# A change to a kernel

A Trainium2 kernel in Tile. Each change is traced through the code before it is run; then its result is given, and at the end why.

## The inputs

From the reference program:

~~~python
D_MODEL = 1024
BATCH = 1
SEQ = 256
DEPTH = 2
GRID_W = 64
CTX_LEN = 256
N_MIXERS = 4
Q_BLOCK = 128
ROPE_THETA = 10000.0
NORM_EPS = 1e-6
CONV_WIDTH = 31
CONV_PAD = CONV_WIDTH // 2
GQA_HEADS = 16
GQA_KV_HEADS = 4
GQA_GROUP = GQA_HEADS // GQA_KV_HEADS
GQA_HEAD_DIM = D_MODEL // GQA_HEADS
POOL_WINDOWS = (2, 4, 8, 16)
POOL_GROUP = D_MODEL // len(POOL_WINDOWS)
MLA_HEADS = 16
MLA_NOPE = 64
MLA_ROPE = 32
MLA_V = 64
MLA_QK = MLA_NOPE + MLA_ROPE
MLA_Q_LORA = 768
MLA_KV_LORA = 256
D_FF = 4 * D_MODEL
N_CONV = (DEPTH + 3) // N_MIXERS
N_GQA = (DEPTH + 2) // N_MIXERS
N_POOL = (DEPTH + 1) // N_MIXERS
N_MLA = DEPTH // N_MIXERS
MEM_LEN = 256
EPS = 1e-6
N_NORMS = 8
D_FF_2 = 2816
RW_HEADS = 8
RW_HEAD_DIM = 64
RW_WIDTH = RW_HEADS * RW_HEAD_DIM
RW_DECAY_RANK = 64
RW_AAA_RANK = 64
RW_GATE_RANK = 128
RW_LN_EPS = 64e-5
RW_SIZES = (RW_WIDTH, RW_WIDTH, RW_WIDTH, RW_DECAY_RANK, RW_AAA_RANK, RW_GATE_RANK)
RT_HEADS = 4
RT_KEY_DIM = 128
RT_VAL_DIM = 128
def setup_inputs(seed=0):
    out = dict(first_inputs(seed))
    for name, value in second_inputs(seed + 1).items():
        if name != "x":
            out[name + "_2"] = value
    return out
def setup_inputs(seed=0):
    import zlib
    import numpy as np
    out = dict(_drawn_inputs(seed))
    spreads = {}
    factors = {'conv_b_dw': 3.282,
     'conv_ln_b': 5.32,
     'gqa_q_norm': 8.0,
     'gqa_k_norm': 8.0,
     'rw_ln_g_2': 4.845,
     'rw_ln_b_2': 4.373,
     'rt_gn_g_2': 3.887,
     'rt_gn_b_2': 3.958,
     'dsa_q_norm_g_2': 6.167,
     'dsa_kv_norm_g_2': 8.0,
     'sc_conv_b_2': 48.675}
    for name, (base, spread) in spreads.items():
        noise = np.random.default_rng([zlib.crc32(name.encode()), seed]).standard_normal(out[name].shape)
        drawn = base * np.exp(spread * noise) if base else spread * noise
        out[name] = __import__('jax').numpy.asarray(drawn.astype(out[name].dtype))
    for name, factor in factors.items():
        out[name] = (out[name] * factor).astype(out[name].dtype)
    return out
~~~

## The kernel

This version passes the check below. Parts that the changes do not touch are left out, as marked.

~~~python
from contextlib import ExitStack
import numpy as np
import concourse.bass as bass
import concourse.tile as tile
from concourse import mybir
from concourse._compat import with_exitstack
F32 = mybir.dt.float32
F32R = mybir.dt.float32r
I32 = mybir.dt.int32
AF = mybir.ActivationFunctionType
ALU = mybir.AluOpType
AX = mybir.AxisListType
PSUM = bass.MemoryType.PSUM
P = 128
# ... lines 15 to 21 stand in the diff
STORE_C = (56, 36)
PE_TAPS = 5
COLS = {}
def _col(name, n):
    COLS[name] = (sum(v[1] for v in COLS.values()), n)
for _n, _c in (
    ("c", 16), ("b_mod", 96), ("norm1_g", 16), ("norm2_g", 16), ("norm_g", 128), ("mem_g", 8),
    ("dw", 31 * 8), ("b_dw", 8), ("ln_g", 8), ("ln_b", 8), ("gq", 1), ("gk", 1),
    ("mu", 14), ("w0", 4), ("a0", 4), ("k_k", 4), ("k_a", 4), ("r_k", 4), ("rln_g", 4), ("rln_b", 4),
    ("gn_g", 4), ("gn_b", 4), ("dq", 2), ("dkv", 1), ("scw", 12), ("scb", 4),
):
# ... lines 33 to 39 stand in the diff
        s.tc, s.nc, s.I, s.out, s.ctx = tc, tc.nc, I, out, ctx
        e = ctx.enter_context
        s.cst = e(tc.tile_pool(name="cst", bufs=1))
# ... lines 43 to 49 stand in the diff
        s.cols = s.cst.tile([P, NCOL], F32, name="cols")
        nc.sync.dma_start(s.cols, I["cols"])
        s.cA = s.cst.tile([P, 256], F32, name="cA")
        nc.sync.dma_start(s.cA, I["cA"])
        s.ident = s.cA[:, 0:128]
        s.bones = s.cA[:, 128:256]
# ... lines 56 to 58 left out
    def col(s, name, i=0, n=1):
        o = COLS[name][0]
        return s.cols[:, o + i:o + i + n]
    def u(s, name, dt=F32):
        return s.up.tile([P, T], dt, name=name, tag="u")
    def w(s, name, dt=F32):
        return s.wp.tile([P, 512], dt, name=name, tag="w")
    def t(s, name, n=T):
        return s.u(name)[:, :n] if n <= T else s.w(name)[:, :n]
    def pair(s, name, wide=False):
        if not wide:
            return s.u(name, F32R), s.u(name, F32R)
        a = s.w(name, F32R).rearrange("p (j t) -> p j t", j=2)
        return a[:, 0], a[:, 1]
    def store(s, sizes):
        c = ExitStack()
# ... lines 75 to 89 stand in the diff
        s.nc.scalar.copy(h, x)
        s.tt(l, x, h.bitcast(F32), ALU.subtract)
    def later_load(s, dst, src):
        with s.tc.issue_after(s.last.ins):
            s.nc.sync.dma_start(dst, src)
    def tr(s, out, a):
        s.nc.tensor.transpose(out, a, s.ident[:a.shape[0], :a.shape[0]])
    def plan(s):
        jobs = lambda name, ms, K=8: [(name, m, k0) for m in ms for k0 in range(0, K, 8)]
        tok = lambda name, ms: [(name, m, h) for m in ms for h in range(2)]
# ... lines 100 to 128 left out
    def request(s, key):
        nc = s.nc
        name, i, k0 = key
        raw = s.raw.tile([P, 1024], F32, name="raw")
        a = s.kvd if name == "kvd" else s.I[name]
        src = a[i, k0] if len(a.shape) == 4 else a[i][:, P * k0:min(P * k0 + 1024, a.shape[2])]
        n = src.shape[1]
        s.last = nc.sync.dma_start(raw[:, :n], src)
# ... lines 137 to 143 stand in the diff
        i = s.used
        assert s.todo[i] == key, (s.todo[i], key)
        s.used += 1
        while s.asked < min(len(s.todo), i + 1 + AHEAD):
# ... lines 148 to 150 left out
    def keep(s, *key):
        raw = s.weight(*key)
# ... lines 153 to 160 left out
        nc.tensor.matmul(ps, ah, bh, start=start, stop=False)
        nc.tensor.matmul(ps, ah, bl, start=False, stop=False)
        nc.tensor.matmul(ps, al, bh, start=False, stop=stop)
    def acc_ps(s, n=512):
        return s.acc.tile([P, 512], F32, name="accp", tag="accp")[:, :n]
    def mps(s, n=512):
        return s.mp.tile([P, 512], F32, name="mpp", tag="mpp")[:, :n]
    def linear(s, jobs, X, n, evac, kmaj=0, cols=P):
        K = len(X)
        jobs = list(jobs)
        groups = ([jobs[:kmaj]] if kmaj else []) + [[j] for j in jobs[kmaj:]]
        for g in groups:
            ps = [s.acc_ps(n) for _ in g]
            for k0 in range(0, K, 8):
                kt = min(8, K - k0)
                ws = [s.weight(name, i, k0) for name, i in g]
                for k in range(k0, k0 + kt):
                    for p, (h, l) in zip(ps, ws):
                        w = slice((k - k0) * P, (k - k0) * P + P)
                        s.mm3(p, h[:, w], l[:, w], X[k][0], X[k][1], k == 0, k == K - 1)
            for p, (name, i) in zip(ps, g):
                evac(i, p)
    def linear_tok(s, jobs, X, toks, evac):
        for name, i in jobs:
            hl = [s.weight(name, i, k0) for k0 in (0, 1)]
            for t in range(toks):
                ps = s.acc_ps(T)
                tok = slice(t * P, t * P + P)
                for k in range(8):
                    w = slice(k % 4 * T, k % 4 * T + T)
# ... lines 191 to 206 stand in the diff
        nt = n // P
        q = len(parts)
        ps = s.mps(nt * q * P)
        pv = ps.rearrange("p (t q f) -> p t q f", t=nt, q=q)
        for j, a in enumerate(parts):
            for i in range(nt):
                s.tr(pv[:, i, j], a[:, i * P:(i + 1) * P])
        ss = s.sm.tile([P, nt], F32, name="ss")
        s.nc.vector.tensor_reduce(ss, ps.rearrange("p (t f) -> p t f", t=nt), AX.X, ALU.add)
        v = s.sm.tile([P, nt], F32, name="nv")
        s.ts(v, ss, 1.0 / div, eps, ALU.mult, ALU.add)
        return s.rsqrt(v, [P, nt])
    def bcast(s, y, n, mul=None):
# ... lines 220 to 227 left out
        ps = s.mps(n)
# ... lines 229 to 235 left out
        ps = s.mps(nt * P)
# ... lines 237 to 242 left out
        ps = s.mps(n)
# ... lines 244 to 246 left out
    class SqSum:
        def __init__(q, s, n, total=KT, apart=True):
            q.s, q.n, q.i, q.total, q.apart, q.acc, q.last = s, n, 0, total, apart, None, None
        def add(q, *xs):
            s = q.s
            sq = s.t("sq", q.n)
            w = q.n // len(xs)
            for v, x in enumerate(xs):
                s.act(sq[:, v * w:v * w + w], x, AF.Square)
            q.i += 1
            if q.acc is None:
                q.acc = sq
            elif q.i == q.total and q.apart:
                q.last = sq
            else:
                a = s.t("sqa", q.n)
                s.tt(a, q.acc, sq, ALU.add)
                q.acc = a
        def parts(q):
            return [q.acc] + ([q.last] if q.last is not None else [])
    def rms(s, x, n=T, eps=1e-6):
        q = s.SqSum(s, n, apart=n <= T)
        for k in range(KT):
# ... lines 270 to 283 stand in the diff
        s.act(s.csil[:, :, 0:2], s.col("c", 0, 16).rearrange("p (v k) -> p k v", v=2), AF.Silu)
        s.mod = [s.cst.tile([P, 48, 2], F32, name=f"mod{i}") for i in range(2)]
    def mod_chunk(s, layer, c):
        nc = s.nc
        ps = s.mps(T)
        for h in range(2):
            raw = s.weight("w_mod", layer * 24 + c, h)
            for j in range(4):
                nc.tensor.matmul(ps[32 * j:32 * j + 32], s.csil[:, 4 * h + j, :], raw[:, j * T:j * T + T],
# ... lines 293 to 295 left out
        pt = s.mps(T)
# ... lines 297 to 307 left out
    def norm_mod(s, layer, gain, shift_part, nv, joint=True):
# ... lines 309 to 311 left out
        X = [[] for _ in range(nv)]
# ... lines 313 to 324 left out
    def split_new(s, x, n, wide=False):
# ... lines 326 to 338 left out
    def mlp(s, layer, X, nv, after=None):
        n = nv * T
        for q in range(4):
            H = [None] * 8
            def ev(m, ps):
                r = s.t("nm", n)
                s.act(r, ps, AF.Relu)
                s.tt(r, r, r, ALU.mult)
                H[m % 8] = s.split_new(r, n, True)
                if after is not None:
                    after(m)
# ... lines 350 to 381 left out
    def conv_layer(s, fill):
        nc = s.nc
        with s.tc.tile_pool(name="cu", bufs=2) as cu:
            g1 = s.mod_gain(0, 1, "norm1_g")
            X = s.norm_mod(0, g1, 0, 2)
# ... lines 387 to 434 left out
    def softmax(s, sp, n, scale, scale_ap=None):
# ... lines 436 to 444 left out
        sm = s.sm.tile([P, 1], F32, name="sme")
        s.act(e, sp, AF.Exp, scale=scale if scale_ap is None else scale_ap, bias=nb, accum_out=sm)
        ri = s.sm.tile([P, 1], F32, name="ri")
        nc.vector.reciprocal(ri, sm)
        s.ts(e, e, ri, None, ALU.mult)
        return e
    def probs_T(s, pr, n, ph, pl, tok):
        nk = n // P
        pt = s.mps(n)
        for j in range(nk):
            s.tr(pt[:, j * P:(j + 1) * P], pr[:, j * P:(j + 1) * P])
        pv = pt.rearrange("p (k q) -> p k q", k=nk)
        for j in range(0, nk, 2):
            w = min(2, nk - j)
# ... lines 459 to 478 stand in the diff
        a = s.u("ra")
        s.tt(a, f, rope[:, 0:T], ALU.mult)
# ... lines 481 to 483 left out
    def gqa_layer(s):
# ... lines 485 to 488 left out
        X, XC = s.norm_mod(1, gain, 0, 2, joint=False)
        with s.tc.tile_pool(name="gqa", bufs=1) as gp:
# ... lines 491 to 507 left out
            for t in range(4):
                x = (X, XC)[t // 2]
                ps = s.acc_ps(T)
                tok = slice(t % 2 * P, t % 2 * P + P)
# ... lines 512 to 550 left out
            def head(m, a):
# ... lines 552 to 554 left out
                for qt in range(2):
                    tok = slice(qt * P, qt * P + P)
# ... lines 557 to 561 left out
                for qt in range(2):
                    tok = slice(qt * P, qt * P + P)
# ... lines 564 to 568 left out
                for t in range(4):
                    f = slice(kt * P, kt * P + P)
# ... lines 571 to 573 left out
            def work():
                for m in range(8):
                    if m % 2 == 0:
                        s.linear([("w_qkv", m), ("w_qkv", m + 1)], X, T, evq)
                    for a in range(2):
# ... lines 579 to 608 stand in the diff
            a = s.u("ga")
            s.tt(a, ps, r, ALU.mult)
            sg[m] = s.u("gb")
            s.act(sg[m], a, AF.Silu)
        def evu(m, ps):
            a = s.u("gu")
            s.tt(a, ps, r, ALU.mult)
            s.tt(a, a, sg.pop(m), ALU.mult)
            H[m] = s.split_new(a, T, m < 12)
# ... lines 618 to 628 stand in the diff
        def evq(m, ps):
            Q[m] = s.split_new(ps, T)
        s.linear([(f"xa_wq{l}", m) for m in range(4)], X, T, evq, kmaj=3)
        KV = s.keep("kvd", l, 0) + s.keep("kvd", l, 1)
        def head(m):
            sps = []
            for qt in range(2):
                tok = slice(qt * P, qt * P + P)
                sp = s.mps(T)
                kh, kl = KV[m // 2]
                ks = slice(m % 2 * T, m % 2 * T + T)
                s.mm3(sp, Q[m][0][:, tok], Q[m][1][:, tok], kh[:, ks], kl[:, ks], True, True)
                sps.append(sp)
            yield
            ph, pl = s.probs_tiles(1)
            for qt in range(2):
                tok = slice(qt * P, qt * P + P)
                pr = s.softmax(sps[qt], T, None, sc[:, qt:qt + 1])
                s.probs_T(pr, T, ph, pl, tok)
            yield
            po = s.acc_ps(T)
            for t in range(2):
                vh, vl = KV[2 + t]
                e = slice(m * P, m * P + P)
# ... lines 653 to 661 stand in the diff
        mu = s.sm.tile(sh, F32, name="gmu")
        nc.vector.tensor_reduce(mu, o, AX.X, ALU.add)
        mm = s.sm.tile(sh, F32, name="gmm")
        s.ts(mm, mu, 1.0 / hd, None, ALU.mult)
        s.tt(o, o, mm.unsqueeze(2).to_broadcast([P, nh, hd]), ALU.subtract)
        sq = s.t("gsq", nh * hd).rearrange("p (h f) -> p h f", h=nh)
        s.act(sq, o, AF.Square)
        va = s.sm.tile(sh, F32, name="gva")
        nc.vector.tensor_reduce(va, sq, AX.X, ALU.add)
        v2 = s.sm.tile(sh, F32, name="gv2")
# ... lines 672 to 744 stand in the diff
        rmask = rm[:, 0:T]
        tri = rm[:, T:2 * T]
        lev = [s.w("lev") for _ in range(2)]
        s.later_load(lev[0], s.I["cW"][:, 512:1024])
        s.later_load(lev[1][:, 0:384], s.I["cW"][:, 1024:1408])
        sh = [None] * 14
# ... lines 751 to 758 stand in the diff
            p = pring[m % 3]
            s.tt(p[:, 1:T + 1], ps, r, ALU.mult)
            d = s.u("ga")
            s.tt(d, p[:, 0:T], p[:, 1:T + 1], ALU.subtract)
            sh[m] = s.u("rsh")
            s.stt(sh[m], d, s.col("mu", m), p[:, 1:T + 1], ALU.mult, ALU.add)
        s.linear([("ev_in", 12), ("ev_in", 13)], X, T, ev, kmaj=2)
# ... lines 766 to 771 left out
        ld, am, gt = [], [], []
# ... lines 773 to 789 left out
        s.linear([("ev_in", m) for m in EV_ORDER], X, T, ev)
        kk = []
        st = s.sm.tile([P, 4, 2, 2], F32, name="kst")
        for m in range(4):
            a = s.u("kk")
            s.ts(a, sh[4 + m], s.col("k_k", m), None, ALU.mult)
            s.head_sums(a, T, st[:, m])
            kk.append(a)
        v = s.sm.tile([P, 16], F32, name="kv_")
        s.ts(v, st.rearrange("p m t h -> p (m t h)"), 1e-24, None, ALU.max)
# ... lines 800 to 808 stand in the diff
            s.ts(a1, am[m], s.col("k_a", m), 1.0, ALU.mult, ALU.add)
            s.tt(kt, a1, sh[4 + m], ALU.mult)
            bq = s.u("gb")
            s.stt(bq, sh[m], s.col("r_k", m), kt, ALU.mult, ALU.mult)
            bps = s.mps(T)
            nc.tensor.matmul(bps, s.bones, bq, start=True, stop=True)
            bon = s.u("bon")
            s.tt(bon, bps, sh[8 + m], ALU.mult)
            rw["bon"].append(bon)
# ... lines 818 to 827 left out
            s.tt(cm, cc, ld[m], ALU.subtract)
# ... lines 829 to 831 left out
            s.act(en, cc, AF.Exp, scale=-1.0)
            s.act(cm, cm, AF.Exp)
            dex = s.sm.tile([P, 1], F32, name="dex")
            s.act(dex, dsum, AF.Exp)
            rw["dex"].append(dex)
# ... lines 837 to 843 stand in the diff
            f1 = s.u("fu1")
            nc.gpsimd.tensor_copy(f1, fu[:, 1].rearrange("p j q -> p (j q)"))
            rw["fu"].append(f1)
            bt = s.u("bt")
            s.stt(bt, am[m], 1.0, kk[m], ALU.add, ALU.mult)
# ... lines 849 to 854 stand in the diff
            tm = s.w("tm")
            nc.scalar.copy(tm, tp)
            pf = s.mps(P)
            nc.tensor.matmul(pf, tm[:, 384:512], tm[:, 0:P], start=True, stop=True)
# ... lines 859 to 884 stand in the diff
                nc.scalar.copy(y0[:, tok], pn[:, P:T])
# ... lines 886 to 895 stand in the diff
        q4 = "p (g q) -> p g q"
        def masked(g, i):
            t, mp = g
            ml = op.tile([P, 4, P], F32, name="ml")
            for j in range(2):
                s.tt(ml[:, 2 * j:2 * j + 2], rw["mg"][2 * mp + j, t][:, :, 0:P],
                     lv(i).unsqueeze(1).to_broadcast([P, 2, P]), ALU.mult)
            return ml
        def flip(xt):
            px = s.mps(512).rearrange(q4, g=4)
# ... lines 906 to 910 left out
        XT, XX = {}, {}
        for g in groups:
            xt = s.w("xt").rearrange(q4, g=4)
            s.tt(xt, masked(g, 0), s.ident.unsqueeze(1).to_broadcast([P, 4, P]), ALU.add)
            XT[g], XX[g] = xt, flip(xt)
        def step(g, i):
            ml = masked(g, i)
            pa = s.mps(512).rearrange(q4, g=4)
            for j in range(4):
                nc.tensor.matmul(pa[:, j], ml[:, j], XX[g][:, j], start=True, stop=True)
            ya = s.w("xy").rearrange(q4, g=4)
            nc.scalar.copy(ya, pa)
            yield
            pb = s.mps(512).rearrange(q4, g=4)
            for j in range(4):
                nc.tensor.matmul(pb[:, j], ya[:, j], XT[g][:, j], start=True, stop=True)
            xt = s.w("xt").rearrange(q4, g=4)
            s.tt(xt, XT[g], pb, ALU.add)
            XT[g] = xt
# ... lines 930 to 989 stand in the diff
            ki = s.u("ki")
            def ev(m, ps):
                if m == 3:
                    s.tt(ki[:72], ps[:72], r[:72], ALU.mult)
                else:
                    s.tt(cq[m], ps, r, ALU.mult)
            s.linear([("od_in", m) for m in range(4)], X, T, ev, kmaj=3)
            wqi = s.keep("dsa", 1, 0)
            wuq = s.keep("dsa", 0, 0)
            q = s.SqSum(s, T, total=2)
# ... lines 1000 to 1013 left out
            pt = s.mps(T)
# ... lines 1015 to 1030 left out
            for m in range(4):
# ... lines 1032 to 1036 left out
                for a in range(2):
                    hd = 2 * m + a
                    for t in range(2):
                        tok = slice(t * P, t * P + P)
# ... lines 1041 to 1049 left out
            NEG, TAKEN = -1.0e38, -3.0e38
            for t in range(2):
                n = (t + 1) * P
                wk = s.u("wk")
                nc.gpsimd.affine_select(wk[:, :n], scr[:, t, :n], pattern=[[-1, n]], compare_op=ALU.is_ge,
                                        fill=NEG, base=t * P, channel_multiplier=1)
# ... lines 1056 to 1103 left out
            def head(hd):
                lh, ll = LQ[hd]
                sms = []
                for t in range(2):
                    n = (t + 1) * P
                    tok = slice(t * P, t * P + P)
# ... lines 1110 to 1114 left out
                for t in range(2):
                    n = (t + 1) * P
                    tok = slice(t * P, t * P + P)
                    sm = s.u("dsm")
# ... lines 1119 to 1125 left out
                OL[hd] = s.split_new(po, T)
                if hd % 2 == 0:
                    return
                yield
                m = hd // 2
                py = s.acc_ps(T)
                for a in range(2):
                    w = slice((2 * m + a) % 4 * P, (2 * m + a) % 4 * P + P)
                    vh, vl = wuv[(2 * m + a) // 4]
# ... lines 1135 to 1143 stand in the diff
    def program(s, upto=None):
        nc = s.nc
        dp = s.ctx.enter_context(s.tc.tile_pool(name="kvd", bufs=1, space=bass.MemoryType.DRAM))
        s.kvd = dp.tile([2, 2, P, 1024], F32, name="kvd")
        xp = s.cst.tile([P, KT, T], F32, name="x")
        s.x = [xp[:, k] for k in range(KT)]
        s.mod_setup()
        with s.tc.tile_pool(name="xc", bufs=1) as cp:
            xc = cp.tile([P, KT, T], F32, name="xc")
            s.xs = [s.x, [xc[:, k] for k in range(KT)]]
            with s.store(STORE_A):
# ... lines 1155 to 1165 left out
                def fill(j):
# ... lines 1167 to 1172 left out
                X = s.norm_mod(0, g, 3, 2)
# ... lines 1174 to 1178 left out
                if upto == "L0_ff":
                    return s.finish(s.x)
            with s.store(STORE_B):
                s.gqa_layer()
                if upto == "L1_mix":
                    return s.finish(s.x)
                g = s.mod_gain(1, 4, "norm2_g")
                X = s.norm_mod(1, g, 3, 1)
                s.mlp(1, X, 1)
# ... lines 1188 to 1199 stand in the diff
    Stack(ctx, tc, I, out).program(upto)
def _consts():
    f = np.float32
# ... lines 1203 to 1206 left out
    C, S = np.zeros((64, T), f), np.zeros((64, T), f)
    for half, ids in enumerate((pos // 64, pos % 64)):
# ... lines 1209 to 1215 left out
    C = np.tile(np.cos(ang), (2, 1))
    S = np.concatenate([-np.sin(ang), np.sin(ang)], 0)
# ... lines 1218 to 1223 left out
    tri = np.concatenate([-(s_ < t_).astype(f), (s_ <= t_).astype(f)], 1)
    lev = [((s_ // (2 * b) == t_ // (2 * b)) & (s_ // b % 2 == 0) & (t_ // b % 2 == 1)).astype(f)
# ... lines 1226 to 1236 left out
def layout(i):
# ... lines 1238 to 1240 left out
    parts = {
# ... lines 1242 to 1270 left out
    ev = i["ev_w_in_2"][0]
# ... lines 1272 to 1275 left out
    rw = [np.concatenate([i["rw_w2_2"][0], z], 0), np.concatenate([z, i["rw_a2_2"][0]], 0), i["rw_g2_2"][0]]
# ... lines 1277 to 1290 left out
def build(nc, arrays, upto=None):
    I = {n: nc.dram_tensor(n, a.shape, F32, kind="ExternalInput").ap() for n, a in arrays.items()}
# ... lines 1293 to 1304 left out
~~~

## The check

Each version is built for the chip and then run in the instruction-level simulator with its race detector on. The run must end, and the outputs must be finite and agree with the reference within bounds. A version can fail by a data race, a semaphore race, a deadlock, NaN or inf, wrong values, a read of memory that it has not written, or a refusal by the build. The simulator fills memory that was never written with NaN and refuses most reads of bytes that still belong to an earlier tile. Tile gives a tile its slot at its first write; tiles of one tag take their slots in the order in which the code first writes them, while other ready work may be reordered; a deadlock over slots is found when the kernel is built.

## Change 1, to the kernel above

~~~diff
--- before.py
+++ after.py
@@ -15,7 +15,7 @@
 D = 1024
 KT = 8
 T = 256
-N_RAW, N_HL, AHEAD = 5, 4, 3
+N_RAW, N_HL, AHEAD = 8, 4, 3
 RAW = ("w_mod", "kvd", "rw_w", "dsa")
 STORE_A = (24, 46)
 STORE_B = (50, 34)
@@ -33,7 +33,8 @@
     _col(_n, _c)
 NCOL = sum(v[1] for v in COLS.values())
 EV_ORDER = (4, 5, 6, 7, 0, 1, 2, 3, 8, 9, 10, 11)
-RT_ORDER = (14, 15, 18, 19, 16, 17, 20, 21, 22, 23, 24, 25)
+RT_ORDER = (14, 18, 15, 19, 16, 20, 17, 21, 22, 23, 24, 25)
+FILL_IN = 2
 OD_ORDER = (4, 8, 12, 5, 9, 13, 6, 10, 14, 7, 11, 15)
 class Stack:
     def __init__(s, ctx, tc, I, out):
@@ -43,7 +44,6 @@
         s.sm = e(tc.tile_pool(name="sm", bufs=6))
         s.raw = e(tc.tile_pool(name="raw", bufs=N_RAW))
         s.wh = e(tc.tile_pool(name="wh", bufs=N_HL))
-        s.wl = e(tc.tile_pool(name="wl", bufs=N_HL))
         s.acc = e(tc.tile_pool(name="acc", bufs=4, space=PSUM))
         s.mp = e(tc.tile_pool(name="mp", bufs=4, space=PSUM))
         nc = s.nc
@@ -75,15 +75,15 @@
         s.up = c.enter_context(s.tc.tile_pool(name="up", bufs=sizes[0]))
         s.wp = c.enter_context(s.tc.tile_pool(name="wp", bufs=sizes[1]))
         return c
-    def tt(s, o, a, b, op):
-        s.nc.vector.tensor_tensor(o, a, b, op)
-    def stt(s, o, a, sc, b, op0, op1):
-        s.nc.vector.scalar_tensor_tensor(o, a, sc, b, op0, op1)
-    def ts(s, o, a, s1, s2, op0, op1=None):
+    def tt(s, o, a, b, op, e=None):
+        (e or s.nc.vector).tensor_tensor(o, a, b, op)
+    def stt(s, o, a, sc, b, op0, op1, e=None):
+        (e or s.nc.vector).scalar_tensor_tensor(o, a, sc, b, op0, op1)
+    def ts(s, o, a, s1, s2, op0, op1=None, e=None):
         if op1 is None:
-            s.nc.vector.tensor_scalar(o, a, s1, None, op0)
+            (e or s.nc.vector).tensor_scalar(o, a, s1, None, op0)
         else:
-            s.nc.vector.tensor_scalar(o, a, s1, s2, op0, op1)
+            (e or s.nc.vector).tensor_scalar(o, a, s1, s2, op0, op1)
     def act(s, o, a, f, **k):
         s.nc.scalar.activation(o, a, f, **k)
     def split(s, h, l, x):
@@ -137,7 +137,7 @@
         if name in RAW:
             return raw[:, :n]
         h = s.wh.tile([P, 1024], F32R, name="wh")
-        l = s.wl.tile([P, 1024], F32R, name="wl")
+        l = raw.bitcast(F32R)
         s.split(h[:, :n], l[:, :n], raw[:, :n])
         return h[:, :n], l[:, :n]
     def weight(s, *key):
@@ -191,16 +191,16 @@
                     h, l = hl[k // 4]
                     s.mm3(ps, X[k][0][:, tok], X[k][1][:, tok], h[:, w], l[:, w], k == 0, k == 7)
                 evac(i, t, ps)
-    def rsqrt(s, v, shape, iters=3):
+    def rsqrt(s, v, shape, e=None):
         y = s.sm.tile(shape, F32, name="nry")
-        s.ts(y.bitcast(I32), v.bitcast(I32), -0.5, float(0x5F3759DF), ALU.mult, ALU.add)
-        for _ in range(iters):
+        s.ts(y.bitcast(I32), v.bitcast(I32), -0.5, float(0x5F3759DF), ALU.mult, ALU.add, e)
+        for _ in range(3):
             a = s.sm.tile(shape, F32, name="nra")
-            s.tt(a, y, y, ALU.mult)
+            s.tt(a, y, y, ALU.mult, e)
             b = s.sm.tile(shape, F32, name="nrb")
-            s.stt(b, a, -0.5, v, ALU.mult, ALU.mult)
+            s.stt(b, a, -0.5, v, ALU.mult, ALU.mult, e)
             y2 = s.sm.tile(shape, F32, name="nry")
-            s.stt(y2, b, 1.5, y, ALU.add, ALU.mult)
+            s.stt(y2, b, 1.5, y, ALU.add, ALU.mult, e)
             y = y2
         return y
     def tok_rstd(s, parts, n, div, eps):
@@ -270,14 +270,12 @@
             q.add(*x(k))
         return s.tok_rstd(q.parts(), n, float(D), eps)
     def prep(s, x, gname, g0, wide=False):
-        X = []
-        for k in range(KT):
-            g = s.col(gname, g0 + k)
-            h, l = s.pair("xp", wide)
-            s.nc.scalar.mul(h, x(k), g)
-            s.stt(l, x(k), g, h.bitcast(F32), ALU.mult, ALU.subtract)
-            X.append((h, l))
-        return X
+        return [s.gained(x(k), s.col(gname, g0 + k), wide) for k in range(KT)]
+    def gained(s, x, g, wide):
+        h, l = s.pair("xp", wide)
+        s.nc.scalar.mul(h, x, g)
+        s.stt(l, x, g, h.bitcast(F32), ALU.mult, ALU.subtract)
+        return h, l
     def mod_setup(s):
         s.csil = s.cst.tile([P, 8, 32], F32, name="csil")
         s.nc.vector.memset(s.csil, 0.0)
@@ -459,20 +457,19 @@
             s.split(ph[j // 2][:, :w, tok], pl[j // 2][:, :w, tok], pv[:, j:j + w])
     def probs_tiles(s, n):
         return [[s.w("pt", F32R).rearrange("p (k t) -> p k t", k=2) for _ in range(n)] for _ in range(2)]
-    def staged(s, units):
-        live = []
-        units = iter(units)
-        more = True
-        while more or live:
-            u = next(units, None) if more else None
-            more = u is not None
-            if more:
+    def staged(s, units, fill=(), n=1):
+        live, units, fill = [], iter(units), iter(fill)
+        while True:
+            u = next(units, None)
+            if u is not None:
                 live.append(u)
+            if not live:
+                return
             for g in reversed(list(live)):
-                try:
-                    next(g)
-                except StopIteration:
+                if next(g, s) is s:
                     live.remove(g)
+            for _ in range(n):
+                next(fill, None)
     def rotate(s, f, o, rope):
         sh = s.u("rsh")
         s.nc.vector.stream_shuffle(sh, f, [(i + 16) % 32 for i in range(32)])
@@ -579,30 +576,73 @@
                         yield head(m, a)
             s.staged(work())
             s.linear([("w_o", m) for m in range(8)], O, T, s.res_mod(1, 2, 1), kmaj=3)
-    def post(s, gname, g0, scale):
+    def post(s, g0, scale, xx=None):
         ho = [None] * KT
-        q = s.SqSum(s, T)
+        acc, late = [None, None], []
         def evac(m, ps):
-            q.add(ps)
+            n = T if xx is not None else 2 * T
+            a, b = s.t("qa", n), s.w("qb")
+            s.act(a[:, 0:T], ps, AF.Square)
             ho[m] = s.u("ho")
-            s.nc.scalar.mul(ho[m], ps, s.col(gname, g0 + m))
-        def finish():
-            y = s.tok_rstd(q.parts(), T, float(D), 1e-6)
+            s.nc.scalar.mul(ho[m], ps, s.col("norm_g", g0 + m))
+            if xx is None:
+                s.act(a[:, T:2 * T], s.x[m], AF.Square)
+            s.act(b[:, 0:T], ho[m], AF.Square)
+            s.tt(b[:, T:2 * T], ho[m], s.x[m], ALU.mult)
+            for i, x in enumerate((a, b)):
+                if m == KT - 1:
+                    late.append(x)
+                elif acc[i] is None:
+                    acc[i] = x
+                else:
+                    s.tt(acc[i], acc[i], x, ALU.add)
+        def sums(i, o):
+            ps = s.mps(2 * T)
+            pv = ps.rearrange("p (t q f) -> p t q f", t=2, f=P)
+            for j, x in enumerate((acc[i], late[i])):
+                for c in range(2):
+                    s.tr(pv[:, c, j], x[:, o + c * P:o + c * P + P])
+            ss = s.sm.tile([P, 2], F32, name="ss")
+            s.nc.vector.tensor_reduce(ss, ps.rearrange("p (t f) -> p t f", t=2), AX.X, ALU.add)
+            return ss
+        def finish(nxt, wide=False):
+            v = s.sm.tile([P, 2], F32, name="nv")
+            s.ts(v, sums(0, 0), 1.0 / D, 1e-6, ALU.mult, ALU.add)
+            y = s.rsqrt(v, [P, 2])
             bc = s.bcast(y, T, None if scale == 1.0 else scale)
+            X = []
             for k in range(KT):
                 s.tt(ho[k], ho[k], bc, ALU.mult)
                 s.tt(s.x[k], s.x[k], ho[k], ALU.add)
+                if nxt is not None:
+                    X.append(s.gained(s.x[k], s.col("norm_g", nxt * 8 + k), wide))
+            if nxt is None:
+                return None
+            x2 = sums(0, T) if xx is None else xx
+            hh, xh = sums(1, 0), sums(1, T)
+            e = s.nc.gpsimd
+            n = [s.sm.tile([P, 2], F32, name="ns") for _ in range(5)]
+            s.ts(n[0], y, scale, None, ALU.mult, e=e)
+            s.tt(n[1], hh, n[0], ALU.mult, e)
+            s.stt(n[2], xh, 2.0, n[1], ALU.mult, ALU.add, e)
+            s.tt(n[3], n[2], n[0], ALU.mult, e)
+            s.tt(n[4], n[3], x2, ALU.add, e)
+            xn = s.sm.tile([P, 2], F32, name="xn")
+            s.ts(xn, n[4], 0.0, None, ALU.max, e=e)
+            v2 = s.sm.tile([P, 2], F32, name="nv")
+            s.ts(v2, xn, 1.0 / D, 1e-6, ALU.mult, ALU.add, e)
+            return (X,) + s.factor(s.rsqrt(v2, [P, 2], e)) + (xn,)
         return evac, finish
-    def pre(s, l, i, wide=False):
-        X = s.prep(lambda k: s.x[k], "norm_g", (l * 8 + i) * 8, wide)
-        y = s.rms(lambda k: [s.x[k]])
+    def factor(s, y):
         yk = s.sm.tile([P, 2], F32, name="yk")
         s.nc.vector.tensor_copy(yk, y)
         r = s.u("rbc")
         s.nc.scalar.copy(r, s.bcast(y, T))
-        return X, yk, r
-    def ffn(s, l, j):
-        X, _, r = s.pre(l, 6 * j, True)
+        return yk, r
+    def pre(s, i, wide=False):
+        X = s.prep(lambda k: s.x[k], "norm_g", i * 8, wide)
+        return (X,) + s.factor(s.rms(lambda k: [s.x[k]])) + (None,)
+    def ffn(s, l, j, X, r, nxt):
         sg = {}
         H = [None] * 22
         def evg(m, ps):
@@ -618,11 +658,10 @@
         for c in range(11):
             for n, e in ((f"ffn_g{l}{j}", evg), (f"ffn_u{l}{j}", evu)):
                 s.linear([(n, 2 * c), (n, 2 * c + 1)], X, T, e, kmaj=2 if c == 0 else 0)
-        ev, fin = s.post("norm_g", (l * 8 + 6 * j + 1) * 8, 0.5)
+        ev, fin = s.post((l * 8 + 6 * j + 1) * 8, 0.5)
         s.linear([(f"ffn_d{l}{j}", m) for m in range(8)], H, T, ev)
-        fin()
-    def xattn(s, l):
-        X, y, _ = s.pre(l, 4)
+        return fin(nxt, j == 1)
+    def xattn(s, l, X, y, xx, nxt):
         sc = s.sm.tile([P, 2], F32, name="xsc")
         s.ts(sc, y, float(np.float32(128.0 ** -0.5)), None, ALU.mult)
         Q, O = [None] * 4, [None] * 4
@@ -653,9 +692,9 @@
                 s.mm3(po, vh[:, e], vl[:, e], ph[0][:, t], pl[0][:, t], t == 0, t == 1)
             O[m] = s.split_new(po, T)
         s.staged(head(m) for m in range(4))
-        ev, fin = s.post("norm_g", (l * 8 + 5) * 8, 1.0)
+        ev, fin = s.post((l * 8 + 5) * 8, 1.0, xx)
         s.linear([(f"xa_wo{l}", m) for m in range(8)], O, T, ev)
-        fin()
+        return fin(nxt, True)
     def group_norm(s, o, nh, hd, eps):
         nc = s.nc
         sh = [P, nh]
@@ -672,73 +711,80 @@
         s.ts(v2, va, 1.0 / hd, eps, ALU.mult, ALU.add)
         y = s.rsqrt(v2, sh)
         s.tt(o, o, y.unsqueeze(2).to_broadcast([P, nh, hd]), ALU.mult)
-    def even_mixer(s):
-        X, yk, r = s.pre(0, 2)
+    def even_mixer(s, X, yk, r, xx, nxt):
         Y = [None] * 8
+        rt = {}
         with s.tc.tile_pool(name="rw", bufs=1) as rp:
-            rw = s.rwkv_in(rp, X, r)
+            rw = s.rwkv_in(rp, X, r, s.ret_proj(X, r, yk, rt))
         with s.tc.tile_pool(name="rwo", bufs=4) as op:
-            s.rwkv_out(op, rw, Y)
-            s.retention(X, r, yk, Y)
-        ev, fin = s.post("norm_g", 3 * 8, 1.0)
+            s.rwkv_out(op, rw, Y, s.ret_attend(rt, Y))
+        ev, fin = s.post(3 * 8, 1.0, xx)
         s.linear([("ev_out", m) for m in range(8)], Y, T, ev)
-        fin()
-    def retention(s, X, r, yk, Y):
+        return fin(nxt)
+    def ret_proj(s, X, r, yk, rt):
         nc = s.nc
-        cR = [s.w("cR") for _ in range(3)]
+        cR = rt["cR"] = [s.w("cR") for _ in range(3)]
         for j in range(3):
             s.later_load(cR[j].rearrange("p (a t) -> p a t", a=2), s.I["cR"][:, 2 * j:2 * j + 2])
-        v = [s.w("rtv") for _ in range(2)]
+        v = rt["v"] = [s.w("rtv") for _ in range(2)]
         def evv(c, t, ps):
             s.ts(v[t][:, c * 256:c * 256 + 256], ps, yk[:, t:t + 1], None, ALU.mult)
-        s.linear_tok([("ev_v", c) for c in range(2)], X, 2, evv)
-        o = [s.w("rto") for _ in range(2)]
-        for hp in range(2):
-            qk = [None] * 4
-            def evqk(m, ps):
-                i = 2 * ((m - 14) // 4) + m % 2
+        for c in range(2):
+            s.linear_tok([("ev_v", c)], X, 2, evv)
+            yield
+        qk = rt["qk"] = [s.w("qkr") for _ in range(4)]
+        g = rt["g"] = [s.w("rtg") for _ in range(2)]
+        def ev(m, ps):
+            h, j = (m - 14) % 4, (m - 14) // 4
+            if j < 2:
                 f = s.w("qk")
                 s.tt(f[:, 0:T], ps, r, ALU.mult)
                 nc.sync.dma_start(f[0:64, T:2 * T], f[64:128, 0:T])
                 nc.sync.dma_start(f[64:128, T:2 * T], f[0:64, 0:T])
                 s.tt(f, f, cR[0], ALU.mult)
-                qk[i] = s.u("qkr")
-                s.tt(qk[i], f[:, 0:T], f[:, T:2 * T], ALU.add)
-            s.linear([("ev_in", m) for m in RT_ORDER[4 * hp:4 * hp + 4]], X, T, evqk)
-            for i in range(2):
-                h = 2 * hp + i
-                q, k = qk[i], qk[2 + i]
-                dm = cR[1 + h // 2][:, h % 2 * T:h % 2 * T + T]
-                s0 = s.mps(384)
-                nc.tensor.matmul(s0[:, 0:T], k[:, 0:P], q, start=True, stop=True)
-                nc.tensor.matmul(s0[:, T:384], k[:, P:T], q[:, P:T], start=True, stop=True)
-                w0 = s.w("rw0")
-                s.tt(w0[:, 0:T], s0[:, 0:T], dm, ALU.mult)
-                s.tt(w0[:, T:384], s0[:, T:384], dm[:, 0:P], ALU.mult)
-                he = slice(h * P, h * P + P)
-                ob = s.mps(T)
-                nc.tensor.matmul(ob[:, 0:P], w0[:, 0:P], v[0][:, he], start=True, stop=True)
-                nc.tensor.matmul(ob[:, P:T], w0[:, P:T], v[0][:, he], start=True, stop=False)
-                nc.tensor.matmul(ob[:, P:T], w0[:, T:384], v[1][:, he], start=False, stop=True)
-                for t in range(2):
-                    nc.scalar.copy(o[t][:, he], ob[:, t * P:t * P + P])
+                s.tt(qk[h][:, j * T:j * T + T], f[:, 0:T], f[:, T:2 * T], ALU.add)
+            else:
+                a = s.u("ga")
+                s.tt(a, ps, r, ALU.mult)
+                s.act(g[h // 2][:, h % 2 * T:h % 2 * T + T], a, AF.Silu)
+        for m in RT_ORDER:
+            s.linear([("ev_in", m)], X, T, ev)
+            yield
+    def ret_attend(s, rt, Y):
+        nc = s.nc
+        cR, v = rt["cR"], rt["v"]
+        o = [s.w("rto") for _ in range(2)]
+        for h in range(4):
+            q, k = rt["qk"][h][:, 0:T], rt["qk"][h][:, T:2 * T]
+            dm = cR[1 + h // 2][:, h % 2 * T:h % 2 * T + T]
+            s0 = s.mps(384)
+            nc.tensor.matmul(s0[:, 0:T], k[:, 0:P], q, start=True, stop=True)
+            nc.tensor.matmul(s0[:, T:384], k[:, P:T], q[:, P:T], start=True, stop=True)
+            w0 = s.w("rw0")
+            s.tt(w0[:, 0:T], s0[:, 0:T], dm, ALU.mult)
+            s.tt(w0[:, T:384], s0[:, T:384], dm[:, 0:P], ALU.mult)
+            yield
+            he = slice(h * P, h * P + P)
+            ob = s.mps(T)
+            nc.tensor.matmul(ob[:, 0:P], w0[:, 0:P], v[0][:, he], start=True, stop=True)
+            nc.tensor.matmul(ob[:, P:T], w0[:, P:T], v[0][:, he], start=True, stop=False)
+            nc.tensor.matmul(ob[:, P:T], w0[:, T:384], v[1][:, he], start=False, stop=True)
+            for t in range(2):
+                nc.scalar.copy(o[t][:, he], ob[:, t * P:t * P + P])
+            yield
         for t in range(2):
             s.group_norm(o[t].rearrange("p (h f) -> p h f", h=4), 4, P, 1e-6)
-        def evg(m, ps):
-            h = m - 22
-            a = s.u("ga")
-            s.tt(a, ps, r, ALU.mult)
-            g = s.u("gb")
-            s.act(g, a, AF.Silu)
+            yield
+        for h in range(4):
             pt = s.mps(T)
             for t in range(2):
                 s.tr(pt[:, t * P:t * P + P], o[t][:, h * P:h * P + P])
             b = s.u("gu")
             s.act(b, pt, AF.Identity, scale=s.col("gn_g", h), bias=s.col("gn_b", h))
-            s.tt(b, b, g, ALU.mult)
+            s.tt(b, b, rt["g"][h // 2][:, h % 2 * T:h % 2 * T + T], ALU.mult)
             Y[4 + h] = s.split_new(b, T)
-        s.linear([("ev_in", m) for m in RT_ORDER[8:]], X, T, evg)
-    def rwkv_in(s, rp, X, r):
+            yield
+    def rwkv_in(s, rp, X, r, fill):
         nc = s.nc
         rm = s.w("rmask")
         s.later_load(rm, s.I["cW"][:, 0:512])
@@ -751,8 +797,8 @@
         pring = [rp.tile([P, T + 1], F32, name=f"rwp{i}") for i in range(3)]
         for p in pring:
             nc.gpsimd.memset(p[:, 0:1], 0.0)
-        aring = [[s.w("ar") for a in range(2)] for i in range(2)]
-        for i in range(2):
+        aring = [[s.w("ar") for a in range(2)] for i in range(3)]
+        for i in range(3):
             for a in range(2):
                 nc.gpsimd.memset(aring[i][a][64 - a * 64:128 - a * 64], 0.0)
         def ev(m, ps):
@@ -800,9 +846,10 @@
         y = s.rsqrt(v, [P, 16]).rearrange("p (m t h) -> p m t h", m=4, t=2)
         for m in range(4):
             s.tt(kk[m], kk[m], s.head_bcast(y[:, m], 2), ALU.mult)
-        rw = dict(gt=gt, lev=lev, bon=[], fu=[], bf=[], dex=[], mg={}, rhs=[], y0=[])
+        rw = dict(gt=gt, lev=lev, bon=[], fu=[], bf=[None] * 4, dex=[], mg={},
+                  rhs=[None] * 4, y0=[None] * 4)
         tv = "p (t q) -> p t q"
-        for m in range(4):
+        def unit(m):
             kt = s.u("ktl")
             s.ts(am[m], am[m], -1.0, None, ALU.add)
             a1 = s.u("ga")
@@ -837,7 +884,7 @@
             fu = s.w("arf").rearrange("p (t j q) -> p t j q", t=2, j=2)
             s.tt(fu[:, :, 0], kk[m].rearrange(tv, t=2), cm.rearrange(tv, t=2), ALU.mult)
             s.tt(fu[:, :, 1], sh[m].rearrange(tv, t=2), ep.rearrange(tv, t=2), ALU.mult)
-            ar = aring[m % 2]
+            ar = aring[m % 3]
             for a in range(2):
                 pp = slice(a * 64, a * 64 + 64)
                 nc.scalar.copy(ar[a][pp], fu[pp].rearrange("p t j q -> p (t j q)"))
@@ -849,6 +896,7 @@
             s.tt(bt, bt, en, ALU.mult)
             ktt = s.u("ktt")
             s.tt(ktt, kt, en, ALU.mult)
+            yield
             tp = s.mps(512)
             for j, src in enumerate((sh[8 + m][:, 0:P], sh[8 + m][:, P:T], bt[:, 0:P], ktt[:, 0:P])):
                 s.tr(tp[:, j * P:j * P + P], src)
@@ -859,26 +907,29 @@
             bf = s.u("bf")
             nc.scalar.copy(bf[:, P:T], pf)
             nc.vector.tensor_copy(bf[:, 0:P], tm[:, 256:384])
-            rw["bf"].append(bf)
+            rw["bf"][m] = bf
             rhs, y0 = s.u("rhs"), s.u("y0")
+            yield
+            trb = tri.unsqueeze(1).to_broadcast([P, 2, T])
+            ngs = []
             for t in range(2):
                 tok = slice(t * P, t * P + P)
                 mg = s.w("mg").rearrange("p (a q) -> p a q", a=2)
                 ng = s.w("ng").rearrange("p (a q) -> p a q", a=2)
-                p1 = s.mps(512).rearrange("p (a q) -> p a q", a=2)
-                p2 = s.mps(512).rearrange("p (a q) -> p a q", a=2)
-                trb = tri.unsqueeze(1).to_broadcast([P, 2, T])
-                for a in range(2):
-                    nc.tensor.matmul(p1[:, a], bt[:, tok], ar[a][:, t * T:t * T + T], start=True, stop=True)
-                for a in range(2):
-                    nc.tensor.matmul(p2[:, a], ktt[:, tok], ar[a][:, t * T:t * T + T], start=True, stop=True)
-                s.tt(mg, p1, trb, ALU.mult)
-                s.tt(ng, p2, trb, ALU.mult)
+                for src, dst in ((bt, mg), (ktt, ng)):
+                    ps = s.mps(512).rearrange("p (a q) -> p a q", a=2)
+                    for a in range(2):
+                        nc.tensor.matmul(ps[:, a], src[:, tok], ar[a][:, t * T:t * T + T], start=True, stop=True)
+                    s.tt(dst, ps, trb, ALU.mult)
                 rw["mg"][m, t] = mg
+                ngs.append(ng)
+            yield
+            for t in range(2):
+                tok = slice(t * P, t * P + P)
                 pn = s.mps(T)
                 for a in range(2):
                     hd = slice(a * 64, a * 64 + 64)
-                    nc.tensor.matmul(pn[hd], tm[:, t * P + a * 64:t * P + a * 64 + 64], ng[:, a],
+                    nc.tensor.matmul(pn[hd], tm[:, t * P + a * 64:t * P + a * 64 + 64], ngs[t][:, a],
                                      start=True, stop=True)
                 nv = s.u("nv")
                 nc.scalar.copy(nv[:, 0:P], pn[:, 0:P])
@@ -886,10 +937,13 @@
                 pt = s.mps(P)
                 s.tr(pt, nv[:, 0:P])
                 nc.scalar.copy(rhs[:, tok], pt)
-            rw["rhs"].append(rhs)
-            rw["y0"].append(y0)
+            rw["rhs"][m] = rhs
+            rw["y0"][m] = y0
+        s.staged((unit(m) for m in range(4)), fill, FILL_IN)
+        for _ in fill:
+            pass
         return rw
-    def rwkv_out(s, op, rw, Y):
+    def rwkv_out(s, op, rw, Y, fill):
         nc = s.nc
         lv = lambda i: rw["lev"][i // 4][:, i % 4 * P:i % 4 * P + P]
         groups = [(t, mp) for t in range(2) for mp in range(2)]
@@ -930,60 +984,66 @@
             if i < 6:
                 yield
                 XX[g] = flip(xt)
-        s.staged(step(g, i) for i in range(1, 7) for g in groups)
+        s.staged((step(g, i) for i in range(1, 7) for g in groups), fill)
+        for _ in fill:
+            pass
         S = [None] * 4
         YO = [None] * 4
-        for t in range(2):
+        def chunk(t, m):
             tok = slice(t * P, t * P + P)
-            for m in range(4):
-                xt = XT[t, m // 2]
-                rhs = rw["rhs"][m]
-                if t == 1:
-                    pas = s.mps(P)
-                    nc.tensor.matmul(pas, rw["fu"][m][:, 0:P], S[m], start=True, stop=True)
-                    s.stt(rhs[:, tok], pas, -1.0, rhs[:, tok], ALU.mult, ALU.add)
-                pu = s.mps(T).rearrange("p (a f) -> p a f", a=2)
-                U = s.u("U")[:, :P]
-                for a in range(2):
-                    nc.tensor.matmul(pu[:, a], xt[:, 2 * (m % 2) + a], rhs[:, tok], start=True, stop=True)
-                for a in range(2):
-                    hd = slice(a * 64, a * 64 + 64)
-                    nc.scalar.copy(U[:, hd], pu[:, a, hd])
+            xt = XT[t, m // 2]
+            rhs = rw["rhs"][m]
+            if t == 1:
+                pas = s.mps(P)
+                nc.tensor.matmul(pas, rw["fu"][m][:, 0:P], S[m], start=True, stop=True)
+                s.stt(rhs[:, tok], pas, -1.0, rhs[:, tok], ALU.mult, ALU.add)
+            pu = s.mps(T).rearrange("p (a f) -> p a f", a=2)
+            U = s.u("U")[:, :P]
+            for a in range(2):
+                nc.tensor.matmul(pu[:, a], xt[:, 2 * (m % 2) + a], rhs[:, tok], start=True, stop=True)
+            for a in range(2):
+                hd = slice(a * 64, a * 64 + 64)
+                nc.scalar.copy(U[:, hd], pu[:, a, hd])
+            yield
+            if t == 0:
+                pS = s.mps(P)
+                nc.tensor.matmul(pS, rw["bf"][m][:, 0:P], U, start=True, stop=True)
+                S[m] = s.u("S")[:, :P]
+                s.tt(S[m], pS, rw["bf"][m][:, P:T], ALU.add)
+                s.stt(S[m], S[m], rw["dex"][m], s.bones, ALU.mult, ALU.mult)
+            if t == 1:
                 py = s.mps(P)
-                if t == 1:
-                    nc.tensor.matmul(py, S[m], rw["fu"][m][:, P:T], start=True, stop=True)
-                    nc.vector.tensor_tensor(rw["y0"][m][:, tok], rw["y0"][m][:, tok], py, ALU.add)
-                    py = s.mps(P)
-                for a in range(2):
-                    hd = slice(a * 64, a * 64 + 64)
-                    nc.tensor.matmul(py[hd], U[:, hd], rw["mg"][m, t][:, a, P:T], start=True, stop=True)
-                if t == 0:
-                    YO[m] = s.u("yo")
-                s.tt(YO[m][:, tok], rw["y0"][m][:, tok], py, ALU.add)
-                if t == 0:
-                    pS = s.mps(P)
-                    nc.tensor.matmul(pS, rw["bf"][m][:, 0:P], U, start=True, stop=True)
-                    S[m] = s.u("S")[:, :P]
-                    s.tt(S[m], pS, rw["bf"][m][:, P:T], ALU.add)
-                    s.stt(S[m], S[m], rw["dex"][m], s.bones, ALU.mult, ALU.mult)
-        for m in range(4):
+                nc.tensor.matmul(py, S[m], rw["fu"][m][:, P:T], start=True, stop=True)
+                s.tt(rw["y0"][m][:, tok], rw["y0"][m][:, tok], py, ALU.add)
+            py = s.mps(P)
+            for a in range(2):
+                hd = slice(a * 64, a * 64 + 64)
+                nc.tensor.matmul(py[hd], U[:, hd], rw["mg"][m, t][:, a, P:T], start=True, stop=True)
+            if t == 0:
+                YO[m] = s.u("yo")
+            s.tt(YO[m][:, tok], rw["y0"][m][:, tok], py, ALU.add)
+            if t == 0:
+                return
+            yield
             pt = s.mps(T)
-            for t in range(2):
-                s.tr(pt[:, t * P:t * P + P], YO[m][:, t * P:t * P + P])
+            for i in range(2):
+                s.tr(pt[:, i * P:i * P + P], YO[m][:, i * P:i * P + P])
             yo = s.u("yot")
             nc.scalar.copy(yo, pt)
+            yield
             s.group_norm(yo.rearrange("p (g f) -> p g f", f=64), 4, 64, 64e-5)
+            yield
             pt = s.mps(T)
-            for t in range(2):
-                s.tr(pt[:, t * P:t * P + P], yo[:, t * P:t * P + P])
+            for i in range(2):
+                s.tr(pt[:, i * P:i * P + P], yo[:, i * P:i * P + P])
             b = s.u("gb")
             s.act(b, pt, AF.Identity, scale=s.col("rln_g", m), bias=s.col("rln_b", m))
             s.tt(b, b, rw["bon"][m], ALU.add)
             s.tt(b, b, rw["gt"][m], ALU.mult)
             Y[m] = s.split_new(b, T)
-    def odd_mixer(s):
+        s.staged(chunk(t, m) for t in range(2) for m in range(4))
+    def odd_mixer(s, X, yk, r, xx, nxt):
         nc = s.nc
-        X, yk, r = s.pre(1, 2)
         Y = [None] * 8
         with s.tc.tile_pool(name="od", bufs=1) as op:
             cq = [s.u("cq") for _ in range(3)]
@@ -1135,9 +1195,9 @@
                     s.mm3(py, vh[:, w], vl[:, w], OL[2 * m + a][0], OL[2 * m + a][1], a == 0, a == 1)
                 Y[m] = s.split_new(py, T)
             s.staged(head(hd) for hd in range(8))
-        ev2, fin = s.post("norm_g", (8 + 3) * 8, 1.0)
+        ev2, fin = s.post((8 + 3) * 8, 1.0, xx)
         s.linear([("od_out", m) for m in range(8)], Y, T, ev2)
-        fin()
+        return fin(nxt)
     def finish(s, x):
         for k in range(KT):
             s.nc.sync.dma_start(s.out[:, k], x[k])
@@ -1188,12 +1248,22 @@
                 if upto == "L1_ff":
                     return s.finish(s.x)
         with s.store(STORE_C):
+            X, y, r, xx = s.pre(0, True)
             for l in range(2):
-                for name, f in (("f1", lambda: s.ffn(l, 0)), ("mix", (s.even_mixer, s.odd_mixer)[l]),
-                                ("xa", lambda: s.xattn(l)), ("f2", lambda: s.ffn(l, 1))):
-                    f()
-                    if upto == f"B{l}_{name}":
-                        return s.finish(s.x)
+                n = 8 * l
+                X, y, r, xx = s.ffn(l, 0, X, r, n + 2)
+                if upto == f"B{l}_f1":
+                    return s.finish(s.x)
+                X, y, r, xx = (s.even_mixer, s.odd_mixer)[l](X, y, r, xx, n + 4)
+                if upto == f"B{l}_mix":
+                    return s.finish(s.x)
+                X, y, r, xx = s.xattn(l, X, y, xx, n + 6)
+                if upto == f"B{l}_xa":
+                    return s.finish(s.x)
+                o = s.ffn(l, 1, X, r, n + 8 if l == 0 else None)
+                if upto == f"B{l}_f2":
+                    return s.finish(s.x)
+                X, y, r, xx = o if l == 0 else (None,) * 4
             s.finish(s.x)
 @with_exitstack
 def stack_kernel(ctx, tc, I, out, upto=None):
~~~

### Trace

**Step 1. Hunks.**
1. `N_RAW` 5 to 8; tag "raw" slots are 4 KiB.
2. `RT_ORDER` reordered, `FILL_IN = 2` added.
3. Pool "wl" removed (4 slots of 4 KiB).
4. `tt`, `stt`, `ts` and `rsqrt` gain an engine argument.
5. `l = raw.bitcast(F32R)`: the split is in place.
6. `prep` goes through `gained`.
7. `staged` takes a fill and a count.
8. `post` gathers four sums; `finish` makes the next X and its norm; new sm tags "ns" and "xn".
9. `pre`, `ffn`, `xattn` and the mixers pass X, y, r and xx.
10. Retention becomes the generators `ret_proj` and `ret_attend`.
11. `aring` 2 to 3; the unit loop becomes staged `unit`.
12. `rwkv_out`: fill, and staged `chunk`.
13. `program` chains the tuples.

**Step 2. In-place split.** ACT copies raw to h. Then `s.tt(l, x, h.bitcast(F32), ALU.subtract)` reads and writes the same addresses. Is the overlap safe? It is exact, and fp32 `tensor_tensor` has no two-port mode, so no second half runs ahead of the first; the Trainium skill limits that hazard to the single-source 2-port modes. ACT's read precedes the DVE write through h. The matmul reads l after an instruction that wrote it as F32R. Whether the builder also objects to the tile's earlier F32 DMA is not shown by any line.

**Step 3. Raw slots.** Raw now lives until the matmul. With kmaj=3, the third `weight` call asks up to index i+5: six tiles, i to i+5. With 8 slots, i+5 needs the slot of i-3, whose matmuls stand earlier in the code. At kmaj=2 five are asked. `linear_tok` takes two keys and asks up to i+4. wh still has 4 slots, and its waits end on matmuls that need only the first tiles. No cycle through the sync queue, since every release precedes the request in code. Space: raw +12 KiB, wl −16 KiB, and ns and xn add some hundreds of bytes. It shrinks.

**Step 4. `staged`.** `next(g, s) is s` detects the end; bodies yield None. An exhausted `units` gives None again. The return occurs when nothing is live. With four `unit`s of three yields there are 7 ticks, so 14 fill calls; `ret_proj` yields 2 + 12 = 14 times and `for _ in fill` drains it. Stages are newest first: tick 3 runs u3 stage 1, u2 stage 2, u1 stage 3, u0 stage 4.

**Step 5. Weight order.** The assertion compares keys with `todo`. The old order was EV_ORDER, ev_v 0, ev_v 1, RT_ORDER. `ret_proj` starts after the EV_ORDER linear and asks ev_v 0, ev_v 1, RT_ORDER one at a time. No other weight is asked in `unit`'s printed lines. The plan is left out; it would have to name RT_ORDER. Mapping: m=14 gives h=0, j=0 (q); m=18 gives h=0, j=1 (k); m=21 gives h=3, j=1; m=22..25 are gates 0..3. The old code used q 14, 15 and k 18, 19 for heads 0, 1. These agree.

**Step 6. aring.** u0 writes ring 0 at tick 0 and last reads it in stage 3, tick 2. u3 (3 % 3 = 0) rewrites it at tick 3. With two rings, u2 would write at tick 2 before u0's read in code; three avoid that. The zero halves are memset for all three.

**Step 7. u slots, 56.** At unit start: X 16, r 1, sh 12, ld, am, gt, kk 4 each, taking the left-out ones as u tiles: 45. The old loop had the same 45 there, since X lived on to retention. Stage 1 frees am, kk, ld, sh[m], sh[4+m] and leaves bon, f1, bt, ktt: 44 at u1, 43 at u2. The old loop left five and freed six per unit: 44, 43, 42. At u3, tick 3, u0's bt and ktt are gone: 40. `rhs` and `y0` take slots only in stage 4. The fill's u tiles ("ga") come only with the gates, late. In `rwkv_out` X's 16 are free and Y[4..7] add 8. No new peak.

**Step 8. w slots, 36.** Tick 5 of `rwkv_in`: rmask 1, lev 2, ring 0's 2, mg 8, ng 4, tm 2, cR 2, v 2, qkr 4 make 27; rtg adds 1, and 1 more in tick 6, while ng and tm fall. Tick 4: 3 + 4 for rings still read + mg 6 + ng 4 + tm 3 + cR 3 + v 2 + qkr 4 = 29. `rwkv_out` base: lev 2, mg 8, cR 2, v 2, qkr 4, rtg 2 = 20; xt up to 5, XX and ya together about 5, rto 2, rw0 1: 33. The gsq tile comes after eight fills, when qkr, cR and v are free. It fits, though near.

**Step 9. PSUM.** Does any mps tile survive a yield? `tp`, `pf`, `ps`, `pn`, `pt`, `s0`, `ob`, `pu`, `pS`, `py` are each made and read within one stage. Four slots are enough.

**Step 10. `post`.** m = 0 sets acc; m = 1..6 add; m = 7 goes to late. Both halves of a (512 wide when xx is None) and all of b are written before use. `sums(0, T)` runs only when xx is None, so a 256-wide a is never over-read. The b half uses s.x[m] before `finish` updates it. With c = y·scale: n1 = hh·c, n2 = 2·xh + n1, n3 = c·n2, n4 = x2 + n3, equal to Σ(x + c·ho)². The max with 0 guards rounding.

**Step 11. GpSimd operands.** hh, xh, x2 are "ss" tiles or xn in SBUF; no PSUM reaches GpSimd. The int seed computes in fp32, as on DVE, then three Newton steps. Its operand forms are immediates or [P,2] tensors. Five ns tiles in six slots fit; ss holds three at once. Where xn is read at all, it is read in the next `finish`, before many xn follow. Whether the builder takes scalar_tensor_tensor on that engine is not contradicted by the pages.

**Step 12. Gains and widths.** nxt = n+2, n+4, n+6, and 8 for the next layer: the old `(l*8+i)`. `ffn` with j=0 gives narrow X to the mixer; `xattn` and j=1 give wide X to `ffn`. These match the old `pre` calls. The last `finish(None)` returns None and is not unpacked.

**Step 13. `chunk`.** chunk(1,0) starts at tick 4; S[0] and YO[0] were set by chunk(0,0) at tick 1. chunk(1,3) at tick 7 follows chunk(0,3)'s second stage at tick 4. t=0 returns early. `step(g,i+1)` starts four ticks after `step(g,i)`, whose flip is two ticks in.

**Step 14. Weighing.** No fault is found. The riskiest new access is the matmul's read of l in raw's bytes; the slot count 8 against six outstanding requests and the F32R write in `split` close it. Remaining doubt lies with builder rules on F32R and GpSimd, and with slots in left-out lines. A pass is forecast.

Verdict before the run: it passes the check (chance of passing: 77 in 100).

### Result

The version was refused by the build.

~~~text
ValueError: I-12697: Engine Pool is invalid for TensorScalarPtr instruction. Must be DVE. A scalar_tensor_tensor runs only on the Vector engine (DVE), and the compiler refuses the program. Use nc.vector.scalar_tensor_tensor
  line 1254, in program: X, y, r, xx = s.ffn(l, 0, X, r, n + 2)
  line 663, in ffn: return fin(nxt, j == 1)
  line 627, in finish: s.stt(n[2], xh, 2.0, n[1], ALU.mult, ALU.add, e)
  line 81, in stt: (e or s.nc.vector).scalar_tensor_tensor(o, a, sc, b, op0, op1)
~~~

## Trying a fix

The build refuses a `scalar_tensor_tensor` on engine Pool: that instruction runs only on DVE. Line 81 in `stt` emits it on the engine argument that the change added. Line 627 in `finish` passes `e = s.nc.gpsimd` for `n[2]`, reached from line 663 in `ffn` and line 1254 in `program`. The `ts` for `n[0]` and the `tt` for `n[1]` were already accepted on that engine. The same slip waits in `rsqrt`, where `finish` passes `e` and two `stt` calls stand in each of three rounds. A repair must give the same arithmetic without that instruction on Pool. Splitting it inside `stt` into a `ts` and a `tt` mends every such call and keeps the small chain on GpSimd, which the change set out to do.

~~~diff
--- before.py
+++ after.py
@@ -79,5 +79,9 @@
         (e or s.nc.vector).tensor_tensor(o, a, b, op)
     def stt(s, o, a, sc, b, op0, op1, e=None):
-        (e or s.nc.vector).scalar_tensor_tensor(o, a, sc, b, op0, op1)
+        if e is None:
+            s.nc.vector.scalar_tensor_tensor(o, a, sc, b, op0, op1)
+        else:
+            s.ts(o, a, sc, None, op0, e=e)
+            s.tt(o, o, b, op1, e)
     def ts(s, o, a, s1, s2, op0, op1=None, e=None):
         if op1 is None:
~~~

No Pool call emits the refused instruction now. The output holds the intermediate, and in all three Pool calls it is a fresh tile distinct from `b`, so no operand is lost and no slot is added. Calls without an engine are unchanged. The integer seed of `rsqrt` and the two-operation `ts` on Pool are not yet shown to build. The mixers were never reached, so their near-full 36 w slots and left-out lines remain the larger risk. Chance of passing: 68 in 100.

The patched version was refused by the build.

~~~text
DOES NOT COMPILE: [INTERNAL_ERROR] [NCC_INLA001] Unhandled exception with message: === BIR verification failed ===
Reason: Instruction output is consumed by FP32r matmult I-305 but is not rounded to FP32r
Instruction: I-252
Opcode: DMACopy
Instruction Source: (DMACopy: I-252)Source Kernel "kernel:"File "kernel.py",line 140
Output index: 0
Argument AP:
Access Pattern: [[1024,128],[1,1024]]
Offset: 0
Memory Location: {raw_251}@SB<0,36384>(128x4096)#Internal DebugInfo: <raw_251||[128, 1024]>
[cut]
~~~

### A second try, on top of the first

The first fault is gone: the refusal over Pool no longer shows, and one that it hid does. The message, cut at its end, says that FP32r matmult I-305 consumes the output of DMACopy I-252, which is not rounded to FP32r; the memory is `raw_251`, 128 by 1024. The DMA in `request` writes `raw` as F32, then the changed line `l = raw.bitcast(F32R)` makes the low part the same bytes, which `mm3` reads. The later subtraction rounds them, but the verifier also counts the DMA as a producer. Step 2 left this question open. A repair needs a separate tile for `l`, so pool `wl` returns. `N_RAW` was raised only because `raw` lived until the matmul; with 8, the pools would hold 12 KiB more than before, so 5 returns too.

~~~diff
--- before.py
+++ after.py
@@ -16,5 +16,5 @@
 KT = 8
 T = 256
-N_RAW, N_HL, AHEAD = 8, 4, 3
+N_RAW, N_HL, AHEAD = 5, 4, 3
 RAW = ("w_mod", "kvd", "rw_w", "dsa")
 STORE_A = (24, 46)
@@ -45,4 +45,5 @@
         s.raw = e(tc.tile_pool(name="raw", bufs=N_RAW))
         s.wh = e(tc.tile_pool(name="wh", bufs=N_HL))
+        s.wl = e(tc.tile_pool(name="wl", bufs=N_HL))
         s.acc = e(tc.tile_pool(name="acc", bufs=4, space=PSUM))
         s.mp = e(tc.tile_pool(name="mp", bufs=4, space=PSUM))
@@ -142,5 +143,5 @@
             return raw[:, :n]
         h = s.wh.tile([P, 1024], F32R, name="wh")
-        l = raw.bitcast(F32R)
+        l = s.wl.tile([P, 1024], F32R, name="wl")
         s.split(h[:, :n], l[:, :n], raw[:, :n])
         return h[:, :n], l[:, :n]
~~~

No matmul reads bytes that a DMA wrote as F32, since only `split` writes `h` and `l`. A raw tile of a split weight is again free after the split, so five slots serve as in the passing kernel. The weight pools take 13 slots of 4 KiB, as there; only tags `ns` and `xn` add space, which could matter if SBUF was almost full. The slot counts of the staged mixers are now the main doubt. Chance of passing: 70 in 100.

The patched version passed the check.

The run confirms that both refusals are gone and that the mixers, left-out lines included, fit their pools; it was not run on a chip. The patch cures the fault. It gives up the in-place split, the eight raw slots and the removal of pool `wl`; the restored `N_RAW` was not tested alone. "No matmul reads bytes that a DMA wrote as F32" is false: `mod_chunk` reads `raw` so. That no FP32r matmul does rests on the build's acceptance, since the body of `keep` is left out.

## Why change 1 failed

Two build rules decide the case, and both come from the messages. A `scalar_tensor_tensor` is valid on the Vector engine only. Before the change `stt` was fixed to `s.nc.vector`, and that protected `rsqrt` as well.

The second rule is that an instruction such as this `DMACopy`, whose output an FP32r matmul consumes, must round it to FP32r. A later rounding write to the same bytes does not excuse the DMA's earlier F32 one. Before the change the low part had its own tile from pool `wl`, which no DMA wrote.

On a chip. The build refuses this version, so no program exists and nothing reaches a chip.

The trace in hindsight. Step 11 went wrong. It reached the right operation and engine, then closed with "Whether the builder takes scalar_tensor_tensor on that engine is not contradicted by the pages". That treats a missing prohibition as permission. The printed code offered the comparison: the kernel before the change put every `scalar_tensor_tensor` on `s.nc.vector`. Step 11 also passed `rsqrt` as "three Newton steps" without naming its `stt` calls.

Step 2 saw the second fault as a question, whether the builder objects to the tile's earlier F32 DMA, and left it open. Step 14 then held that "the F32R write in `split`" helped to close the risk of the matmul's read of `l`. It does not, because the DMA's write of the same bytes still counts. Step 14 ranked that read highest, which was apt, but as a matter of access; its "builder rules on F32R and GpSimd" named both faults and got only the remaining doubt.

Step 9 asks whether any `mps` tile survives a yield, and its list leaves out `sp`: the printed `head` in `xattn` keeps two of them across a yield in `sps`. The change left that pattern as it was, and it decided nothing here.

The patched version keeps the u and w tiles of steps 7 and 8 and their pool sizes, and it passed. It takes back the in-place split and the eight raw slots, so its pass neither confirms nor refutes the slot argument of step 3.

To carry over. When a change adds an engine argument to shared helpers, list every operation that can reach the new engine through them, nested helpers included, and leave each one open until something shows that engine accepts it. Here `tensor_tensor` and `tensor_scalar` could move to Pool and `scalar_tensor_tensor` could not. When a change lets a tile share bytes under a new dtype, list every writer of those bytes, the first DMA included, and count a question about one as a risk until it is answered.
